# A change to a kernel

A Trainium2 kernel in raw Bass for eight cores. Each change is traced through the code before it is run; then its result is given, and at the end why.

## The inputs

From the reference program:

~~~python
D_MODEL = 1024
BATCH = 1
SEQ = 1024
DEPTH = 1
N_HEADS = 8
HEAD_DIM = 64
ATTN_WIDTH = N_HEADS * HEAD_DIM
IDX_HEADS = 8
IDX_DIM = 64
IDX_SCALE = (IDX_HEADS ** -0.5) * (IDX_DIM ** -0.5)
TOPK_MAX = 256
Q_BLOCK = 128
POOL_WINDOWS = (2, 4, 8, 16)
POOL_GROUPS = len(POOL_WINDOWS)
POOL_WIDTH = 512
POOL_GROUP_WIDTH = POOL_WIDTH // POOL_GROUPS
N_BRANCHES = 2
D_FF = -(-8 * D_MODEL // (3 * 256)) * 256
RMS_EPS = 1e-6
NEG_BIG = -1e30
IN_COLS = (ATTN_WIDTH, HEAD_DIM, HEAD_DIM, IDX_HEADS * IDX_DIM, IDX_DIM, IDX_HEADS,
           POOL_WIDTH, N_BRANCHES * D_MODEL)
D_IN = int(sum(IN_COLS))
IN_SPLITS = [int(c) for c in np.cumsum(IN_COLS)[:-1]]
kernel_name = "hybrid_dsa_pool_gated_block"
_drawn_inputs = setup_inputs
def setup_inputs(seed: int = 0) -> dict:
    key = jax.random.key(seed)
    ks = jax.random.split(key, 16)
    f32 = jnp.float32
    def w(k, shape, fan_in):
        return jax.random.normal(k, shape, f32) * (fan_in ** -0.5)
    def gain(k, shape):
        return 1.0 + 0.02 * jax.random.normal(k, shape, f32)
    L = DEPTH
    return {
        "x": jax.random.normal(ks[0], (BATCH, SEQ, D_MODEL), f32),
        "norm_mix": gain(ks[1], (L, D_MODEL)),
        "w_in": w(ks[2], (L, D_MODEL, D_IN), D_MODEL),
        "q_norm": gain(ks[3], (L, HEAD_DIM)),
        "k_norm": gain(ks[4], (L, HEAD_DIM)),
        "w_pool_group": w(ks[5], (L, POOL_GROUPS, POOL_GROUP_WIDTH, POOL_GROUP_WIDTH), POOL_GROUP_WIDTH),
        "pool_scale": gain(ks[6], (L, POOL_WIDTH)),
        "w_branch_attn": w(ks[7], (L, ATTN_WIDTH, D_MODEL), ATTN_WIDTH),
        "w_branch_pool": w(ks[8], (L, POOL_WIDTH, D_MODEL), POOL_WIDTH),
        "w_out": w(ks[9], (L, D_MODEL, D_MODEL), D_MODEL),
        "norm_ffn": gain(ks[10], (L, D_MODEL)),
        "w_ffn_gate": w(ks[11], (L, D_MODEL, D_FF), D_MODEL),
        "w_ffn_up": w(ks[12], (L, D_MODEL, D_FF), D_MODEL),
        "w_ffn_down": w(ks[13], (L, D_FF, D_MODEL), D_FF),
    }
def setup_inputs(seed=0):
    import zlib
    import numpy as np
    out = dict(_drawn_inputs(seed))
    spreads = {}
    factors = {'q_norm': 8.0, 'k_norm': 8.0, 'pool_scale': 5.833, 'norm_ffn': 4.348}
    for name, (base, spread) in spreads.items():
        noise = np.random.default_rng([zlib.crc32(name.encode()), seed]).standard_normal(out[name].shape)
        drawn = base * np.exp(spread * noise) if base else spread * noise
        out[name] = __import__('jax').numpy.asarray(drawn.astype(out[name].dtype))
    for name, factor in factors.items():
        out[name] = (out[name] * factor).astype(out[name].dtype)
    return out
~~~

## The kernel

This version passes the check below. Parts that the changes do not touch are left out, as marked.

~~~python
from contextlib import ExitStack
import numpy as np
import concourse.bass as bass
from concourse import mybir
F32 = mybir.dt.float32
F32R = mybir.dt.float32r
F16 = mybir.dt.float16
BF16 = mybir.dt.bfloat16
I32 = mybir.dt.int32
U8 = mybir.dt.uint8
ALU = mybir.AluOpType
ACT = mybir.ActivationFunctionType
AX = mybir.AxisListType
CORES = 8
P = 128
S = 1024
D = 1024
KD = D // P
HALF = 512
HD = 64
NH = 8
IH = 8
AW = NH * HD
KA = AW // P
POOL_WINDOWS = (2, 4, 8, 16)
G = len(POOL_WINDOWS)
NT = S // P
F = 2816
FB = 256
NB = F // FB
KEEP = 256
RMS_EPS = 1e-6
IDX_SCALE = (IH ** -0.5) * (HD ** -0.5)
SLOPES = [2.0 ** (-8.0 * (h + 1) / NH) for h in range(NH)]
MASKED = -3.0e38
# ... lines 36 to 39 left out
QUARTER = HALF // 2
ONE_STEP = 1.25 * 2.0 ** -24
K = 4
RUN = P // K
HALO = max(POOL_WINDOWS)
BEFORE = K * HALO
EXT = BEFORE + P
# ... lines 47 to 54 stand in the diff
FIRST_GROUP = 1 + max(u for u, (_, g) in enumerate(UNITS) if g == 0)
OUT_BANKS = (1, 3)
KEY_BANKS = (3, 0)
C_Q, C_K, C_V, C_QI = 0, AW, AW + HD, AW + 2 * HD
C_KI = C_QI + IH * HD
C_WI = C_KI + HD
C_U = C_WI + IH
C_GA = C_U + G * P
C_GP = C_GA + D
UNIT = 2048
EARLY = [f"{name}.{k}" for name in ("qi", "q", "u", "gp1", "gp0", "ga0", "ga1", "bp", "ba") for k in range(2)]
EARLY += [f"wo{j}.{k}" for k in range(2) for j in range(2)]
FFN = ["gu0.0", "gu0.1"]
for _b in range(NB):
    FFN += ([f"gu{_b + 1}.0", f"gu{_b + 1}.1"] if _b + 1 < NB else []) + [f"down{_b}"]
ITEMS = EARLY + FFN
AT = {name: n for n, name in enumerate(ITEMS)}
N_EARLY = len(EARLY)
RING = 11
# ... lines 74 to 76 left out
S_GAIN, S_GAIN2, S_GQ, S_GK, S_PSC, S_POS = 0, KD, 2 * KD, 2 * KD + 1, 2 * KD + 2, 2 * KD + 2 + G
N_SMALL = S_POS + 1
def hybrid_block(nc):
    def given(name, shape):
        return nc.dram_tensor(name, shape, F32, kind="ExternalInput").ap()
    x_tiles = given("x_tiles", [NT, P, KD * P])
    x_halo = given("x_halo", [K * HALO, D])
# ... lines 84 to 90 stand in the diff
    out = nc.dram_tensor("out", [P, D], F32, kind="ExternalOutput").ap()
    with ExitStack() as ctx:
# ... lines 93 to 98 stand in the diff
            return a
        ring_at = place["at"]
        ring = sb("ring", [P, RING, UNIT])
        after_ring = place["at"]
        place["at"] = ring_at
        ring_lo = sb("ring_lo", [P, RING, UNIT], F32R)
        assert place["at"] == after_ring
        ki_hi, ki_lo = sb("ki_hi", [P, S], F32R), sb("ki_lo", [P, S], F32R)
        qi_st = sb("qi_st", [P, IH, P], F32R)
        scores = sb("scores", [P, S])
# ... lines 109 to 113 left out
        high = sb("high", [P, HIGH, UNIT], F32R)
# ... lines 115 to 117 left out
        small = sb("small_sb", [P, N_SMALL])
        gq = sb("gq", [P, 1])
        inv_count = sb("inv_count_sb", [P, G, P])
        w_wi = sb("w_wi_sb", [P, KD, IH])
        w_group = sb("w_group_sb", [P, G, P])
        kv_nat = sb("kv_nat", [P, NT, 2 * HD])
        ki_dup = sb("ki_dup", [P, NT, 2, HD])
        h_at = place["at"]
# ... lines 126 to 132 stand in the diff
        reached = sb("reached", [P, S], U8, 1)
        g_at = place["at"]
        g_pool, g_attn = sb("g_pool", [P, D]), sb("g_attn", [P, D])
        after_g = place["at"]
# ... lines 137 to 144 left out
        own_hi, own_lo = sb("own_hi", [P, KD, P], F32R), sb("own_lo", [P, KD, P], F32R)
        assert place["at"] == after_own
        place["at"] = g_at
        gate_hi1 = sb("gate_hi1", [P, UNIT], F32R)
        assert place["at"] == after_g
        place["at"] = after_own
        ms, rs = sb("ms", [P, NT + 1]), sb("rs", [P, NT + 1])
        ssq2 = sb("ssq2", [P, 1])
        ss_rows, ms_rows, rs_rows = sb("ss_rows", [P, 2]), sb("ms_rows", [P, 2]), sb("rs_rows", [P, 2])
# ... lines 154 to 159 stand in the diff
        signs, still_needed, step = sb("signs", [P, 1]), sb("still_needed", [P, 1]), sb("step", [P, 1])
        kept_from = sb("kept_from", [P, 1])
        negative, threshold = (sb(name, [P, 1], I32) for name in ("negative", "threshold"))
        kss, krs = sb("kss", [P, NT]), sb("krs", [P, NT])
        qss, qrs = sb("qss", [P, NH]), sb("qrs", [P, NH])
        row_max, neg_max = sb("row_max", [P, len(UNITS)]), sb("neg_max", [P, len(UNITS)])
        row_sum, row_inv = sb("row_sum", [P, len(UNITS)]), sb("row_inv", [P, len(UNITS)])
        heads_out = sb("heads_out", [P, 2, HD])
# ... lines 168 to 174 stand in the diff
        place["at"] = shared
        kn = sb("kn", [P, NT, 2, HD])
        relu = sb("relu", [P, len(SCORE_BANKS), HALF])
        q_nat, q_s = sb("q_nat", [P, AW]), sb("q_s", [P, NH, 2, HD])
# ... lines 179 to 183 left out
        place["at"] = max(place["at"], shared + 4 * (2 * S + 2 * NT * HG * P + KA * P + UNIT))
# ... lines 185 to 189 left out
        probs_t = sb("probs_t", [P, HG * 2, NT, P])
# ... lines 191 to 206 left out
        h2_f = sb("h2_f", [P, KD, P])
        h2_hi, h2_lo = sb("h2_hi", [P, KD, P], F32R), sb("h2_lo", [P, KD, P], F32R)
# ... lines 209 to 218 left out
        junk_k = sb("junk_k", [P, NT, HD])
# ... lines 220 to 222 left out
        ps = ctx.enter_context(nc.psum_tensor("ps", [P, 8, HALF], F32))
        def pair(b):
            return ps[:, b:b + 2, :].rearrange("p b n -> p (b n)")
        def turned(u):
            return pair(4) if UNITS[u][0] > 1 else ps[:, 4 + u % 2 if u else 6, :]
        def sums_at(t):
# ... lines 229 to 236 stand in the diff
        weights_used, key_done, sq_done, small_landed = sem("weights_used"), sem("key_done"), sem("sq_done"), sem("small_landed")
        key_landed = [sem(f"key_landed{k}") for k in range(4)]
        rows_landed = [sem(f"rows_landed{j}") for j in range(2)]
        wi_landed, own_landed = sem("wi_landed"), sem("own_landed")
        count_landed, group_landed, y_done, y_stored = sem("count_landed"), sem("group_landed"), sem("y_done"), sem("y_stored")
        set_up, ones_ready, iota_done, ident_ready = sem("set_up"), sem("ones_ready"), sem("iota_done"), sem("ident_ready")
        ms_done, rs_done, rowsq_done = sem("ms_done"), sem("rs_done"), sem("rowsq_done")
        rowscaled_done, rowturn_done = sem("rowscaled_done"), sem("rowturn_done")
        msrows_done, rsrows_done, mark_ready, kv_done = sem("msrows_done"), sem("rsrows_done"), sem("mark_ready"), sem("kv_done")
# ... lines 246 to 252 left out
        kih_done, sqr_done, qih_done = sem("kih_done"), sem("sqr_done"), sem("qih_done")
        is_done, acc_done, relu_done, gq_done = sem("is_done"), sem("acc_done"), sem("relu_done"), sem("gq_done")
# ... lines 255 to 261 left out
        wi_done, qil_done, widx_done, kil_done = sem("wi_done"), sem("qil_done"), sem("widx_done"), sem("kil_done")
        spread_done, bias_done, qk_done, attn_done = sem("spread_done"), sem("bias_done"), sem("qk_done"), sem("attn_done")
        ba_first, merged_done, t2_done, lo_done = sem("ba_first"), sem("merged_done"), sem("t2_done"), sem("lo_done")
        h2l_done, actl_done, y_first, masks_done = sem("h2l_done"), sem("actl_done"), sem("y_first"), sem("masks_done")
# ... lines 266 to 272 stand in the diff
        lastlo_done = sem("lastlo_done")
        lg_done, ri_done, gated_done = sem("lg_done"), sem("ri_done"), sem("gated_done")
        engines = ctx.enter_context(nc.Block())
        def landed(eng, n):
            eng.wait_ge(w_landed[n % RING], 16 * (n // RING + 1))
        def tile_landed(eng, t, quarter):
            if t == 0:
                eng.wait_ge(first_landed[quarter], 16)
            elif quarter == 0:
# ... lines 282 to 284 left out
        def wide(name):
            return chunks(ring[:, AT[name] % RING, :], 4)
        def deep(name):
            return chunks(ring[:, AT[name] % RING, :], 2)
        @engines.sync
        def _(sp):
            def load_tile(t):
                if t >= 4:
                    sp.wait_ge(key_done, t - 3)
                    sp.wait_ge(sq_done, t - 3)
                sp.dma_start(x_t[:, t % 4, :, :], chunks(x_tiles[t], KD)).then_inc(x_landed[t % 4], 16)
            def load_unit(n):
# ... lines 297 to 305 stand in the diff
            load_tile(3)
            sp.dma_start(m_pool[0:K * HALO, :], x_halo).then_inc(rows_landed[1], 16)
            for t in range(4, NT):
# ... lines 309 to 311 left out
            sp.dma_start(w_wi[:], w_wi_in).then_inc(wi_landed, 16)
            load_unit(2)
            load_unit(3)
            sp.dma_start(inv_count[:].rearrange("p g n -> p (g n)"),
                         inv_count_in.broadcast_to([P, G * P])).then_inc(count_landed, 16)
            sp.dma_start(w_group[:], w_group_in).then_inc(group_landed, 16)
            for n in range(4, len(ITEMS)):
                load_unit(n)
                if n == AT["ga1.1"] + RING:
                    sp.wait_ge(weights_used, AT["ga1.1"] + 1)
                    sp.dma_start(x_own[:], x_rows).then_inc(own_landed, 16)
            for j in range(2):
                sp.wait_ge(y_done, j + 1)
                sp.dma_start(out[:, j * HALF:(j + 1) * HALF], y[:, j * HALF:(j + 1) * HALF]).then_inc(y_stored, 16)
            sp.wait_ge(y_stored, 32)
        @engines.gpsimd
        def _(pool):
# ... lines 329 to 331 left out
            pool.iota(key_minus_row[:], [[1, S]], base=0, channel_multiplier=0,
                      allow_small_or_imprecise_dtypes=True).then_inc(iota_done, 1)
# ... lines 334 to 336 left out
            def tile_norm(t):
                pool.wait_ge(ms_done, t + 1)
                pool.tensor_tensor(rs[:, t:t + 1], ms[:, t:t + 1], minus_half[:, 0:1], ALU.pow).then_inc(rs_done, 1)
            def rows_norm(j):
                n = ROW_PARTS[j]
                pool.wait_ge(rowsq_done, j + 1)
                pool.tensor_scalar(ms_rows[0:n, j:j + 1], ss_rows[0:n, j:j + 1], 1.0 / D, RMS_EPS, ALU.mult, ALU.add).then_inc(msrows_done, 1)
                pool.wait_ge(msrows_done, j + 1)
                pool.tensor_tensor(rs_rows[0:n, j:j + 1], ms_rows[0:n, j:j + 1], minus_half[0:n, 0:1], ALU.pow).then_inc(rsrows_done, 1)
            for t in range(NT):
                tile_norm(t)
# ... lines 348 to 353 stand in the diff
            pool.wait_ge(kms_done, 1)
            pool.tensor_tensor(krs[:], kss[:], minus_half[:, 0:NT], ALU.pow).then_inc(krs_done, 1)
            pool.wait_ge(krs_done, 1)
# ... lines 357 to 364 stand in the diff
                landed(pool, AT[SPLIT[n]])
                pool.tensor_copy(gate_hi[n], ring[:, slot, :]).then_inc(gateh_done, 1)
                pool.wait_ge(gateh_done, n + 1)
                pool.tensor_tensor(ring_lo[:, slot, :], ring[:, slot, :], gate_hi[n].bitcast(F32), ALU.subtract).then_inc(gatel_done, 1)
            pool.wait_ge(is_done, len(INDEXED))
            gate_parts(0)
            pool.wait_ge(qnat_done, 2)
            pool.tensor_tensor(q_sq[:].rearrange("p g n -> p (g n)"), q_nat[:], q_nat[:], ALU.mult).then_inc(qsq_done, 1)
            pool.wait_ge(qsq_done, 1)
            heads = chunks(q_sq[:].rearrange("p g n -> p (g n)"), NH)
            width = HD // 2
            while width > 1:
                pool.tensor_tensor(heads[:, :, 0:width], heads[:, :, 0:width], heads[:, :, width:2 * width], ALU.add).then_inc(qsum_done, 1)
                pool.wait_ge(qsum_done, HD.bit_length() - width.bit_length())
                width //= 2
            pool.tensor_tensor(qss[:], heads[:, :, 0], heads[:, :, 1], ALU.add).then_inc(qsum_done, 1)
            pool.wait_ge(qsum_done, HD.bit_length() - 1)
            pool.tensor_scalar(qss[:], qss[:], 1.0 / HD, RMS_EPS, ALU.mult, ALU.add).then_inc(qms_done, 1)
# ... lines 383 to 385 left out
            for o in range(2):
                pool.tensor_tensor(q_s[:, :, o, :], chunks(q_nat[:], NH), qrs[:].unsqueeze(2).broadcast_to([P, NH, HD]),
                                   ALU.mult).then_inc(qs_done, 1)
# ... lines 389 to 391 left out
            for g, w in enumerate(POOL_WINDOWS):
                pool.wait_ge(upad_done, 2 * (g + 1))
                src, d, k, at = u_pad[:, g], 1, 0, HALO - w
                while d < w:
                    pool.tensor_tensor(win[k][:, :, at + 2 * d - 1:], src[:, :, at + 2 * d - 1:],
                                       src[:, :, at + d - 1:HALO + RUN - d], ALU.add).then_inc(win_done, 1)
# ... lines 398 to 400 left out
                pool.tensor_tensor(src[:, :, HALO:], src[:, :, HALO:], chunks(inv_count[:, g, :], K),
                                   ALU.mult).then_inc(win_done, 1)
                sums += 1
                pool.wait_ge(win_done, sums)
                pool.tensor_tensor(chunks(pooled[:, g, :], K), src[:, :, HALO:], u_pad[:, g, :, HALO:],
                                   ALU.subtract).then_inc(pooled_done, 1)
                pool.wait_ge(pooled_done, g + 1)
            for half in range(2):
# ... lines 409 to 411 left out
                pool.tensor_tensor(k_lo[:, cols], k_f[:, cols], k_hi[:, cols].bitcast(F32), ALU.subtract).then_inc(kl_done, 1)
# ... lines 413 to 415 left out
            pool.tensor_tensor(q_st[HD:P], q_f[HD:P], q_st[HD:P].bitcast(F32), ALU.subtract).then_inc(ql_done, 1)
            def output_parts(n):
# ... lines 418 to 421 left out
                pool.tensor_tensor(ring_lo[:, slot, :], ring[:, slot, :], wo_hi[n].bitcast(F32), ALU.subtract).then_inc(wol_done, 1)
# ... lines 423 to 429 left out
            for j in range(2):
                cols = slice(j * HALF, (j + 1) * HALF)
                pool.wait_ge(bpool_done, j + 1)
                pool.tensor_tensor(m_pool[:, cols], m_pool[:, cols], g_pool[:, cols], ALU.mult).then_inc(mpool_done, 1)
# ... lines 434 to 437 left out
            pool.tensor_tensor(rs[:, NT:NT + 1], ms[:, NT:NT + 1], minus_half[:, 0:1], ALU.pow).then_inc(rs2_done, 1)
            f = len(FFN) - 1
            slot, part = (N_EARLY + f) % RING, slice(0, UNIT // 2)
            pool.wait_ge(hi_done, f + 1)
            pool.tensor_tensor(ring_lo[:, slot, part], ring[:, slot, part], high[:, (f + 2) % HIGH, part].bitcast(F32),
                               ALU.subtract).then_inc(lastlo_done, 1)
        @engines.scalar
        def _(act):
            def key_out(t):
                act.wait_ge(key_done, t + 1)
                act.wait_ge(rs_done, t + 1)
                src, norm = ps[:, 4 + t % 4, :], rs[:, t:t + 1]
                act.activation(kv_nat[:, t, :], src[:, 0:2 * HD], ACT.Copy, scale=norm).then_inc(kv_done, 1)
# ... lines 451 to 454 left out
            def index_keys(half):
                act.wait_ge(kit_done, 4 * (half + 1))
                act.activation(ki_hi[:, half * HALF:(half + 1) * HALF], ps[:, 2 + half, :], ACT.Copy).then_inc(kih_done, 1)
            for j in range(4):
                act.dma_start(x_t[:, 0, 2 * j:2 * j + 2, :], chunks(x_tiles[0], KD)[:, 2 * j:2 * j + 2]).then_inc(first_landed[j], 16)
# ... lines 460 to 478 left out
            def index_queries(b):
                act.wait_ge(qi_made, b + 1) if b < IH // 2 - 1 else used(act, "qi.1")
                for o in range(2):
                    rows = slice(o * HD, (o + 1) * HD)
                    act.activation(qi_st[rows, 2 * b + o, :], ps[rows, QI_BANKS[b], 0:P], ACT.Copy).then_inc(qih_done, 1)
# ... lines 484 to 487 left out
            for i in range(len(INDEXED)):
                if i in QUERIES_AT:
                    index_queries(QUERIES_AT[i])
                act.wait_ge(is_done, i + 1)
                if i >= len(SCORE_BANKS):
                    act.wait_ge(acc_done, i - len(SCORE_BANKS) + 1)
                act.activation(relu[:, i % len(SCORE_BANKS), :], ps[:, SCORE_BANKS[i % len(SCORE_BANKS)], :],
                               ACT.Relu).then_inc(relu_done, 1)
            def keys_high(half, cols):
                act.wait_ge(kt_done, half + 1)
                act.activation(k_hi[:, half * HALF + cols.start:half * HALF + cols.stop], ps[:, KEY_BANKS[half], cols], ACT.Copy,
                               scale=small[:, S_GK:S_GK + 1]).then_inc(kh_done, 1)
            def keys_full(half, cols):
                act.activation(k_f[:, half * HALF + cols.start:half * HALF + cols.stop], ps[:, KEY_BANKS[half], cols], ACT.Copy,
                               scale=small[:, S_GK:S_GK + 1]).then_inc(kf_done, 1)
# ... lines 503 to 516 left out
            def pad_rows(g):
                act.wait_ge(u_first, 1) if g < 2 else used(act, "u.1")
                act.activation(u_pad[:, g, :, HALO:], chunks(padded(g)[:, BEFORE:], K), ACT.Copy).then_inc(upad_done, 1)
# ... lines 520 to 524 left out
            def queries_high(half):
                act.wait_ge(qt_done, 1)
                act.wait_ge(gq_done, 1)
                heads, src = queries(half)
                act.activation(q_st[:, :, heads, :], src, ACT.Copy, scale=gq[:]).then_inc(qh_done, 1)
            def queries_full(half):
                heads, src = queries(half)
                act.activation(q_f[HD:P, :, heads, :], src[HD:P], ACT.Copy, scale=gq[HD:P, :]).then_inc(qf_done, 1)
# ... lines 533 to 537 left out
            def pool_map(g):
                act.wait_ge(group_done, 1)
                act.activation(pool_t[:, g, :], ps[:, 2, g * P:(g + 1) * P], ACT.Copy,
                               scale=small[:, S_PSC + g:S_PSC + g + 1]).then_inc(pt_done, 1)
# ... lines 542 to 566 left out
            act.wait_ge(kept_done, 2)
# ... lines 568 to 573 left out
            def branch_pool(j):
                act.wait_ge(bp_first, 1) if j == 0 else used(act, "bp.1")
                act.activation(m_pool[:, j * HALF:(j + 1) * HALF], ps[:, 6 + j, :], ACT.Copy).then_inc(bpool_done, 1)
# ... lines 577 to 582 left out
            def probs_out(u):
# ... lines 584 to 587 left out
                act.activation(probs_t[:, u % 4, 0:n, :], chunks(turned(u)[:, 0:n * P], n), ACT.Copy).then_inc(probst_done, 1)
# ... lines 589 to 606 left out
            for j in range(2):
                act.wait_ge(mt_done, j + 1)
                act.activation(merged_hi[:, 4 * j:4 * j + 4, :], chunks(ps[:, 2 * j, :], 4), ACT.Copy).then_inc(mergedt_done, 1)
# ... lines 610 to 617 left out
            act.activation(ms[:, NT:NT + 1], ssq2[:], ACT.Copy, scale=1.0 / D, bias=RMS_EPS).then_inc(ms2_done, 1)
            act.activation(warm[:], ones[:, 0:1], ACT.Silu)
            rounded = HIGH
            for b in range(NB):
# ... lines 622 to 626 left out
                act.activation(silu[:, b % 2, :], ps[:, 2 + b % 2, 0:FB], ACT.Silu, scale=rs[:, NT:NT + 1]).then_inc(silu_done, 1)
# ... lines 628 to 633 left out
                act.activation(act_hi[:, b % 2, :, :], chunks(ps[:, 4 + b % 2, 0:2 * P], 2), ACT.Copy).then_inc(acth_done, 1)
# ... lines 635 to 639 left out
        def _(pe):
# ... lines 641 to 704 left out
            def turn_rows(j):
# ... lines 706 to 708 left out
                for c in range(KD):
                    dst = ps[:, 3, c * n:(c + 1) * n] if j else ps[:, 1 + c // 4, (c % 4) * P:(c % 4 + 1) * P]
# ... lines 711 to 738 left out
            pe.wait_ge(ms_done, NT)
            def index_queries(b):
                if b == 1:
                    pe.wait_ge(kv_done, 3 * (NT - 1))
                if b == 2:
                    pe.wait_ge(kil_done, 1)
                last = narrow("qi", ps[:, QI_BANKS[b], 0:P], slice(b * P, (b + 1) * P), own, b == IH // 2 - 1)
                if b < IH // 2 - 1:
                    last.then_inc(qi_made, 1)
            index_queries(0)
            turn_index_key(NT - 3)
            turn_index_key(NT - 2)
            pe.wait_ge(wi_landed, 16)
            for c in range(KD):
                last = nc.tensor.matmul(ps[:, 1, 0:IH], own(c), w_wi[:, c, :], start=c == 0, stop=c == KD - 1)
            last.then_inc(wi_done, 1)
            turn_index_key(NT - 1)
# ... lines 756 to 761 left out
                    last.then_inc(kt_done, 1)
            pe.wait_ge(kv_done, 3 * NT)
            for i, (h, half) in enumerate(INDEXED):
# ... lines 765 to 781 stand in the diff
            turn_keys()
            for g in range(G):
                at = BEFORE - K * POOL_WINDOWS[g]
                last = narrow("u", ps[:, 7 - g // 2, (g % 2) * EXT + at:(g % 2 + 1) * EXT], slice(g * P, (g + 1) * P),
# ... lines 786 to 814 left out
            def distances(u):
                pe.wait_ge(bias_done, 1 if keys_of(u) <= HALF else 2)
# ... lines 817 to 840 left out
            def turn_heads(u):
                pe.wait_ge(scaled_done, u + 1)
                nc.tensor.transpose(ps[0:HD, 6 + u % 2, P:2 * P], heads_out[:, u % 2, :], ident[:]).then_inc(turned_done, 1)
# ... lines 844 to 883 left out
            branch("ba", OUT_BANKS[0], 0, attn_chunk, slice(2, 4)).then_inc(ba_first, 1)
            branch("ba", OUT_BANKS[1], 1, attn_chunk, slice(2, 4))
            def turn_merged(j):
                pe.wait_ge(merged_done, j + 1)
                turn(ps[:, 2 * j, :], merged[:, j * HALF:(j + 1) * HALF], 4).then_inc(mt_done, 1)
            def output(j, k, between=None):
# ... lines 890 to 894 left out
                dst = ps[:, 4 + j, :]
                for c in range(4):
                    if c == 2 and between is not None:
                        turn_x2(between)
                    nc.tensor.matmul(dst, merged_hi[:, 4 * k + c, :], hi[:, c, :], start=k == 0 and c == 0, stop=False)
                    nc.tensor.matmul(dst, merged_hi[:, 4 * k + c, :], lo[:, c, :], start=False, stop=False)
                pe.wait_ge(mergedl_done, k + 1)
                for c in range(4):
                    last = nc.tensor.matmul(dst, merged_lo[:, 4 * k + c, :], hi[:, c, :], start=False, stop=k == 1 and c == 3)
                last.then_inc(weights_used, 1)
            def turn_x2(j):
                pe.wait_ge(x2_done, j + 1)
                turn(ps[:, j, :], x_own[:, j * HALF:(j + 1) * HALF], 4).then_inc(t2_done, 1)
# ... lines 908 to 913 left out
            def three(dst, s_hi, s_lo, m_hi, m_lo, first, last):
                nc.tensor.matmul(dst, s_hi, m_hi, start=first, stop=False)
                nc.tensor.matmul(dst, s_hi, m_lo, start=False, stop=False)
                return nc.tensor.matmul(dst, s_lo, m_hi, start=False, stop=last)
# ... lines 918 to 924 stand in the diff
            def gate_up(b, k):
                if b >= 2 and k == 0:
                    pe.wait_ge(act_done, b - 1)
# ... lines 928 to 930 left out
                dst = ps[:, 2 + b % 2, :]
                for c in range(4):
                    if b == k == 0 and c == 2:
                        turn_x2(1)
                    nc.tensor.matmul(dst, h2_hi[:, 4 * k + c, :], hi[:, c, :], start=k == 0 and c == 0, stop=False)
                    nc.tensor.matmul(dst, h2_hi[:, 4 * k + c, :], lo[:, c, :], start=False, stop=False)
                if b == 0:
                    pe.wait_ge(h2l_done, k + 1)
                for c in range(4):
                    last = nc.tensor.matmul(dst, h2_lo[:, 4 * k + c, :], hi[:, c, :], start=False, stop=k == 1 and c == 3)
# ... lines 941 to 947 left out
            def down(b, halves=(0, 1)):
                hi, lo = parts(f"down{b}", 2)
                pe.wait_ge(acth_done, b + 1)
# ... lines 951 to 956 stand in the diff
                    if j == 0 and b == NB - 1:
                        last.then_inc(y_first, 1)
                if 1 in halves:
# ... lines 960 to 962 left out
            for b in range(NB):
                if b + 1 < NB:
                    gate_up(b + 1, 0)
                turn_act(b)
                if b + 1 < NB:
                    gate_up(b + 1, 1)
                if b == NB - 1:
                    down(b - 1, (1,))
                down(b, (0,) if b == NB - 2 else (0, 1))
        @engines.vector
        def _(dve):
            def minus(dst, a, b):
# ... lines 975 to 991 stand in the diff
            for t in range(NT):
                dve.wait_ge(sq_done, t + 1)
                if t >= 2:
# ... lines 995 to 1000 stand in the diff
                    nc.vector.tensor_scalar(row_tiles[j][0:n, :], row_tiles[j][0:n, :], rs_rows[0:n, j:j + 1], None,
                                            ALU.mult).then_inc(rowscaled_done, 1)
                if t >= 1:
                    mean(t - 1)
                if t == 5:
                    dve.wait_ge(rowturn_done, 1)
                    for half in range(2):
                        part = slice(4 * half, 4 * half + 4)
                        nc.vector.tensor_tensor(h_t[:, part, BEFORE:], chunks(ps[:, 1 + half, :], 4), gain(S_GAIN + 4 * half, 4, P),
                                                ALU.mult).then_inc(ht_done, 1)
                if t == 6:
                    dve.wait_ge(rowturn_done, 2)
                    nc.vector.tensor_tensor(h_t[:, :, 0:BEFORE], chunks(ps[:, 3, :], KD), gain(S_GAIN, KD, K * HALO),
                                            ALU.mult).then_inc(ht_done, 1)
            mean(NT - 1)
            dve.wait_ge(masks_done, 2)
            nc.vector.scalar_tensor_tensor(key_minus_row[:], scores[:], PENALTY / MASKED, key_minus_row[:], ALU.mult,
                                           ALU.add).then_inc(masks_done, 1)
            dve.wait_ge(ident_ready, 1)
            for h in range(NH):
                nc.vector.tensor_scalar(spread[:, :, h, :], chunks(ident[:], K), SLOPES[h], None, ALU.mult).then_inc(spread_done, 1)
            def index_keys(half):
                cols = slice(half * HALF, (half + 1) * HALF)
                dve.wait_ge(kih_done, half + 1)
                minus(ki_lo[:, cols], ps[:, 2 + half, :], ki_hi[:, cols].bitcast(F32)).then_inc(kil_done, 1)
            def index_queries(b):
                for o in range(2):
                    rows, other = slice(o * HD, (o + 1) * HD), slice((1 - o) * HD, (2 - o) * HD)
                    dve.wait_ge(qih_done, 2 * b + o + 1)
                    minus(qi_st[other, 2 * b + o, :], ps[rows, QI_BANKS[b], 0:P],
                          qi_st[rows, 2 * b + o, :].bitcast(F32)).then_inc(qil_done, 1)
            index_keys(0)
# ... lines 1033 to 1057 stand in the diff
            nc.vector.tensor_scalar(threshold[:], negative[:], 1 << TOP_BIT, None, ALU.bitwise_xor).then_inc(threshold_done, 1)
            dve.wait_ge(mark_ready, 1)
            for n, b in enumerate(range(TOP_BIT, -1, -1), 1):
                dve.wait_ge(threshold_done, n)
                count_reached(threshold[:].bitcast(F32), ALU.is_ge, counts, n + 1, slice(0, SPLIT_COLS),
                              (S - SPLIT_COLS - 2 * KEEP) / 2)
                dve.wait_ge(signs_counted, n)
                nc.vector.tensor_scalar(flip_mark, signs[:], 0.5, counts[:], ALU.mult, ALU.is_gt).then_inc(flips_done, 1)
# ... lines 1066 to 1070 left out
            count_reached(threshold[:].bitcast(F32), ALU.is_gt, above, TOP_BIT + 3)
            dve.wait_ge(step_done, 1)
            nc.vector.scalar_tensor_tensor(kept_from[:], above[:], float(KEEP), step[:], ALU.is_ge, ALU.mult).then_inc(kept_done, 1)
            dve.wait_ge(kept_done, 1)
            nc.vector.tensor_tensor(kept_from[:], threshold[:].bitcast(F32), kept_from[:], ALU.add).then_inc(kept_done, 1)
            dve.wait_ge(kept_done, 2)
            nc.vector.tensor_scalar(equal[:], scores[:], kept_from[:], None, ALU.is_equal).then_inc(select_step, 1)
            dve.wait_ge(select_step, 1)
            nc.vector.tensor_tensor_scan(rank[:], equal[:], equal[:], 0.0, ALU.add, ALU.max).then_inc(select_step, 1)
            dve.wait_ge(select_step, 2)
            dve.wait_ge(needed_done, 1)
            nc.vector.scalar_tensor_tensor(above[:], rank[:, S - 1:S], 0.5, still_needed[:], ALU.mult, ALU.add).then_inc(select_step, 1)
            dve.wait_ge(select_step, 3)
            for half in range(2):
                cols = slice(half * HALF, (half + 1) * HALF)
                nc.vector.scalar_tensor_tensor(rank[:, cols], rank[:, cols], above[:], sign_out[:, cols], ALU.is_gt,
                                               ALU.add).then_inc(select_step, 1)
# ... lines 1088 to 1090 left out
            def row_maximum(u):
# ... lines 1092 to 1094 left out
                nc.vector.tensor_scalar(neg_max[:, u:u + 1], row_max[:, u:u + 1], -1.0, None, ALU.mult).then_inc(nm_done, 1)
# ... lines 1096 to 1098 left out
            def scaled(u):
                dve.wait_ge(pv_done, u + 1)
                dve.wait_ge(ri_done, u + 1)
                nc.vector.tensor_scalar(heads_out[:, u % 2, :], ps[:, 6 + u % 2, 0:HD], row_inv[:, u:u + 1], None,
                                        ALU.mult).then_inc(scaled_done, 1)
# ... lines 1104 to 1123 left out
            def remainder(f, cols=slice(0, UNIT)):
                slot = (N_EARLY + f) % RING
                dve.wait_ge(hi_done, f + 1)
                minus(ring_lo[:, slot, cols], ring[:, slot, cols], high[:, (f + 2) % HIGH, cols].bitcast(F32)).then_inc(lo_done, 1)
            remainder(0)
            def merged_low(j):
                part = slice(4 * j, 4 * j + 4)
                dve.wait_ge(mergedt_done, j + 1)
                minus(merged_lo[:, part, :], chunks(ps[:, 2 * j, :], 4), merged_hi[:, part, :].bitcast(F32)).then_inc(mergedl_done, 1)
            dve.wait_ge(gattn_done, 3)
            for j in range(2):
                cols = slice(j * HALF, (j + 1) * HALF)
                dve.wait_ge(ba_first, 1) if j == 0 else used(dve, "ba.1")
                nc.vector.tensor_tensor(merged[:, cols], ps[:, OUT_BANKS[j], :], g_attn[:, cols], ALU.mult).then_inc(gated_done, 1)
                dve.wait_ge(gated_done, j + 1)
                dve.wait_ge(mpool_done, j + 1)
                nc.vector.tensor_tensor(merged[:, cols], merged[:, cols], m_pool[:, cols], ALU.add).then_inc(merged_done, 1)
# ... lines 1141 to 1146 left out
            def with_residual(j):
                cols = slice(j * HALF, (j + 1) * HALF)
                used(dve, f"wo{j}.1")
                nc.vector.tensor_tensor(x_own[:, cols], ps[:, 4 + j, :], x_own[:, cols], ALU.add).then_inc(x2_done, 1)
            def h2_full(j):
                dve.wait_ge(t2_done, j + 1)
                nc.vector.tensor_tensor(h2_f[:, 4 * j:4 * j + 4, :], chunks(ps[:, j, :], 4), gain(S_GAIN2 + 4 * j, 4, P),
                                        ALU.mult).then_inc(h2f_done, 1)
            def h2_low(j):
                part = slice(4 * j, 4 * j + 4)
                dve.wait_ge(h2h_done, j + 1)
                minus(h2_lo[:, part, :], h2_f[:, part, :], h2_hi[:, part, :].bitcast(F32)).then_inc(h2l_done, 1)
# ... lines 1159 to 1164 left out
            remainder(3)
            taken = HIGH
            dve.wait_ge(rs2_done, 1)
            for b in range(NB):
                if b == NB - 1:
                    remainder(len(FFN) - 1, slice(UNIT // 2, 3 * UNIT // 4))
                dve.wait_ge(silu_done, b + 1)
                if b >= 2:
                    dve.wait_ge(actturn_done, b - 1)
                nc.vector.scalar_tensor_tensor(act_nat[:, b % 2, :], ps[:, 2 + b % 2, FB:2 * FB], rs[:, NT:NT + 1],
                                               silu[:, b % 2, :], ALU.mult, ALU.mult).then_inc(act_done, 1)
# ... lines 1176 to 1188 stand in the diff
                        taken += 1
            for j in range(2):
                cols = slice(j * HALF, (j + 1) * HALF)
                dve.wait_ge(y_first, 1) if j == 0 else used(dve, FFN[-1])
                nc.vector.tensor_tensor(y[:, cols], ps[:, 6 + j, :], x_own[:, cols], ALU.add).then_inc(y_done, 1)
def chunked(w):
    return np.ascontiguousarray(w.reshape(-1, P, w.shape[1]).transpose(1, 0, 2))
def kernel(x, norm_mix, w_in, q_norm, k_norm, w_pool_group, pool_scale, w_branch_attn, w_branch_pool, w_out,
# ... lines 1197 to 1199 left out
    rows = np.asarray(x)[0]
    w = np.asarray(w_in)[0]
    gate, up, down = np.asarray(w_ffn_gate)[0], np.asarray(w_ffn_up)[0], np.asarray(w_ffn_down)[0]
    cols = {"qi": w[:, C_QI:C_QI + IH * HD], "q": w[:, C_Q:C_Q + AW], "u": w[:, C_U:C_U + G * P],
            "bp": np.asarray(w_branch_pool)[0], "ba": np.asarray(w_branch_attn)[0]}
    for j in range(2):
        cols[f"gp{j}"] = w[:, C_GP + j * HALF:C_GP + (j + 1) * HALF]
        cols[f"ga{j}"] = w[:, C_GA + j * HALF:C_GA + (j + 1) * HALF]
        cols[f"wo{j}"] = np.asarray(w_out)[0][:, j * HALF:(j + 1) * HALF]
    for b in range(NB):
        cols[f"gu{b}"] = np.concatenate([gate[:, b * FB:(b + 1) * FB], up[:, b * FB:(b + 1) * FB]], axis=1)
    units = {f"down{b}": chunked(down[b * FB:(b + 1) * FB]).reshape(P, UNIT) for b in range(NB)}
    for name, a in cols.items():
        for k in range(2):
            n = a.shape[0] // 2
# ... lines 1215 to 1221 stand in the diff
    }
    padded = np.concatenate([np.zeros((HALO, D), rows.dtype), rows])
    twice = [np.concatenate([np.asarray(a)[0]] * 2).reshape(P, 1) for a in (q_norm, k_norm)]
    in_maps, owns = [], []
    for core in range(CORES):
        starts = [k * (S // K) + core * RUN for k in range(K)]
        own = np.concatenate([np.arange(at, at + RUN) for at in starts])
        halos = np.concatenate([padded[[at + j for at in starts]] for j in range(HALO)])
        owns.append(own)
        counts = [1.0 / np.minimum(own + 1, width) for width in POOL_WINDOWS]
        in_maps.append(dict(
            shared,
            x_halo=np.ascontiguousarray(halos),
            x_rows=np.ascontiguousarray(rows[own]),
            inv_count=np.concatenate(counts).astype(np.float32).reshape(1, G * P),
            small=np.ascontiguousarray(np.concatenate(
                [np.asarray(norm_mix)[0].reshape(KD, P).T, np.asarray(norm_ffn)[0].reshape(KD, P).T, twice[0], twice[1],
                 np.asarray(pool_scale)[0].reshape(G, P).T, own.astype(np.float32).reshape(P, 1)], axis=1))))
# ... lines 1240 to 1242 left out
    y = np.empty_like(rows)
    for core in range(CORES):
        y[owns[core]] = res.results[core]["out"]
    return y.reshape(1, S, D)
~~~

## The check

Each version is built for the chip and then run in the instruction-level simulator with its race detector on. The run must end, and the outputs must be finite and agree with the reference within bounds. A version can fail by a data race, a semaphore race, a deadlock, NaN or inf, wrong values, a read of memory that it has not written, or a refusal by the build. The simulator fills memory that was never written with NaN and refuses most reads of bytes that still belong to an earlier tile.

## Change 1, to the kernel above

~~~diff
--- before.py
+++ after.py
@@ -47,8 +47,9 @@
 ROW_PARTS = (P, BEFORE)
 QI_BANKS = (0, 6, 2, 7)
 SCORE_BANKS = (4, 5, 1, 0)
-INDEXED = [(h, half) for b in range(IH // 2) for half in range(2) for h in (2 * b, 2 * b + 1)]
-QUERIES_AT = {4 * b - 2: b for b in range(1, IH // 2)}
+INDEXED = [item for b in range(IH // 2) for item in ((2 * b, 0), (2 * b + 1, 0), (2 * b, 1))]
+QUERIES_AT = {3 * b - 1: b for b in range(1, IH // 2)}
+LATE = P // 2
 HG = 2
 HPG = NH // HG
 UNITS = [(1, 0), (3, 0), (2, 0), (0, 0), (3, 1), (2, 1), (1, 1), (0, 1)]
@@ -84,7 +85,7 @@
     x_rows = given("x_rows", [P, D])
     small_in = given("small", [P, N_SMALL])
     inv_count_in = given("inv_count", [1, G * P])
-    w_key_in = given("w_key", [P, KD, 3 * HD])
+    w_key_in = given("w_key", [P, KD + KD * 3 * HD])
     w_wi_in = given("w_wi", [P, KD, IH])
     w_group_in = given("w_group", [P, G, P])
     w_ring = given("w_ring", [len(ITEMS), P, UNIT])
@@ -93,6 +94,8 @@
         def sem(name):
             return ctx.enter_context(nc.semaphore(name))
         place = {"at": (nc.sbuf_base + 63) // 64 * 64}
+        def chunks(ap, n):
+            return ap.rearrange("p (c n) -> p c n", c=n)
         def sb(name, shape, dt=F32, size=4):
             a = nc.alloc_sbuf_tensor_at(name, shape, dt, offset=place["at"])
             place["at"] += (size * int(np.prod(shape[1:])) + 31) // 32 * 32
@@ -126,7 +129,12 @@
         h_t = sb("h_t", [P, KD, EXT])
         key_minus_row = sb("key_minus_row", [P, S])
         after_h = place["at"]
+        bias_at = place["at"]
         bias = sb("bias", [P, S], F32R)
+        after_bias = place["at"]
+        place["at"] = bias_at
+        late_sums = sb("late_sums", [P, HALF])
+        place["at"] = after_bias
         match_at = place["at"]
         equal, rank = sb("equal", [P, S], F16, 2), sb("rank", [P, S], F16, 2)
         after_match = place["at"]
@@ -154,6 +162,8 @@
         row_tiles = (x_own, m_pool)
         minus_half = sb("minus_half", [P, NH])
         w_idx = sb("w_idx", [P, IH])
+        w_late = sb("w_late", [P, IH // 2])
+        qi_late = sb("qi_late", [P, IH // 2, P], F32R)
         flip_word = sb("flip_word", [P, 1], I32)
         flip_mark = flip_word[:].bitcast(U8)[:, 1:2]
         counts, above = sb("counts", [P, 1]), sb("above", [P, 1])
@@ -168,7 +178,8 @@
         warm = sb("warm", [P, 1])
         shared = place["at"]
         x_t = sb("x_t", [P, 4, KD, P])
-        w_key = sb("w_key_sb", [P, KD, 3 * HD])
+        w_key_all = sb("w_key_sb", [P, KD + KD * 3 * HD])
+        w_key = chunks(w_key_all[:, KD:], KD)
         x_sq = sb("x_sq", [P, 2, KD * P])
         x_sqr = sb("x_sqr", [P, 2, P])
         key_end = place["at"]
@@ -229,8 +240,6 @@
             return ps[:, 4 + t % 4, 3 * HD:3 * HD + 1] if t < NT - 1 else ps[:, 0, 0:1]
         def keys_of(u):
             return 2 * P * (UNITS[u][0] + 1)
-        def chunks(ap, n):
-            return ap.rearrange("p (c n) -> p c n", c=n)
         w_landed = [sem(f"w_landed{k}") for k in range(RING)]
         x_landed = [sem(f"x_landed{k}") for k in range(4)]
         first_landed = [sem(f"first_landed{k}") for k in range(4)]
@@ -266,7 +275,8 @@
         counted, flips_done, threshold_done, select_step = sem("counted"), sem("flips_done"), sem("threshold_done"), sem("select_step")
         signs_counted = sem("signs_counted")
         signs_done, needed_done, step_done = sem("signs_done"), sem("needed_done"), sem("step_done")
-        kept_done, qi_made = sem("kept_done"), sem("qi_made")
+        kept_done, qi_made, late_ready = sem("kept_done"), sem("qi_made"), sem("late_ready")
+        qilate_done = sem("qilate_done")
         scaled_done, turned_done, woh_done, wol_done, mergedl_done = sem("scaled_done"), sem("turned_done"), sem("woh_done"), sem("wol_done"), sem("mergedl_done")
         ownhi_done, ownlo_done = sem("ownhi_done"), sem("ownlo_done")
         gateh_done, gatel_done = sem("gateh_done"), sem("gatel_done")
@@ -297,9 +307,10 @@
                 if n >= RING:
                     sp.wait_ge(weights_used, n - RING + 1)
                 sp.dma_start(ring[:, n % RING, :], w_ring[n]).then_inc(w_landed[n % RING], 16)
+            for j in range(4):
+                part = slice(KD + 6 * j * HD if j else 0, KD + 6 * (j + 1) * HD)
+                sp.dma_start(w_key_all[:, part], w_key_in[:, part]).then_inc(key_landed[j], 16)
             sp.dma_start(small[:], small_in).then_inc(small_landed, 16)
-            for j in range(4):
-                sp.dma_start(w_key[:, 2 * j:2 * j + 2], w_key_in[:, 2 * j:2 * j + 2]).then_inc(key_landed[j], 16)
             load_tile(1)
             load_tile(2)
             sp.dma_start(x_own[:], x_rows).then_inc(rows_landed[0], 16)
@@ -348,6 +359,18 @@
                 if t < 2:
                     rows_norm(t)
             pool.memset(flip_word[:], 1 << (MARK - 1)).then_inc(mark_ready, 1)
+            pool.wait_ge(masks_done, 2)
+            pool.tensor_copy(late_sums[:], scores[:, HALF:]).then_inc(late_ready, 1)
+            pool.wait_ge(rs_done, NT)
+            pool.wait_ge(mark_ready, 1)
+            pool.wait_ge(late_ready, 1)
+            pool.memset(late_sums[0:LATE, :], 0.0).then_inc(late_ready, 1)
+            pool.wait_ge(late_ready, 2)
+            def late_queries(b):
+                pool.wait_ge(qih_done, 2 * b + 2)
+                pool.wait_ge(qil_done, 2 * b + 2)
+                pool.tensor_copy(chunks(qi_late[:, b, :], 2), qi_st[:, 2 * b:2 * b + 2, LATE:]).then_inc(qilate_done, 1)
+            late_queries(0)
             pool.wait_ge(kv_done, 3 * NT)
             pool.wait_ge(key_done, NT)
             pool.tensor_scalar(kss[:], kss[:], 1.0 / HD, RMS_EPS, ALU.mult, ALU.add).then_inc(kms_done, 1)
@@ -357,8 +380,10 @@
             for o in range(2):
                 pool.tensor_tensor(kn[:, :, o, :], kv_nat[:, :, 0:HD], krs[:].unsqueeze(2).broadcast_to([P, NT, HD]),
                                    ALU.mult).then_inc(kn_done, 1)
+            for b in range(1, IH // 2):
+                late_queries(b)
             pool.wait_ge(ownhi_done, 1)
-            pool.wait_ge(acc_done, len(INDEXED))
+            pool.wait_ge(acc_done, len(INDEXED) + 1)
             pool.tensor_tensor(own_lo[:], h_t[:, :, BEFORE:], own_hi[:].bitcast(F32), ALU.subtract).then_inc(ownlo_done, 1)
             def gate_parts(n):
                 slot = AT[SPLIT[n]] % RING
@@ -765,17 +790,20 @@
                 if i in QUERIES_AT:
                     index_queries(QUERIES_AT[i])
                 if i == 2:
-                    pe.wait_ge(widx_done, 1)
-                pe.wait_ge(qih_done, h + 1)
-                pe.wait_ge(qil_done, h + 1)
+                    pe.wait_ge(widx_done, 3)
+                pe.wait_ge(qih_done, h + half + 1)
+                pe.wait_ge(qil_done, h + half + 1)
                 pe.wait_ge(kih_done, half + 1)
                 pe.wait_ge(kil_done, half + 1)
                 if i >= len(SCORE_BANKS):
                     pe.wait_ge(relu_done, i - len(SCORE_BANKS) + 1)
                 cols = slice(half * HALF, (half + 1) * HALF)
                 dst = ps[:, SCORE_BANKS[i % len(SCORE_BANKS)], :]
-                nc.tensor.matmul(dst, qi_st[:, h, :], ki_hi[:, cols], start=True, stop=False)
-                nc.tensor.matmul(dst, qi_st[:, h, :], ki_lo[:, cols], start=False, stop=True).then_inc(is_done, 1)
+                if half:
+                    pe.wait_ge(qilate_done, h // 2 + 1)
+                rows = qi_late[:, h // 2, :] if half else qi_st[:, h, :]
+                nc.tensor.matmul(dst, rows, ki_hi[:, cols], start=True, stop=False)
+                nc.tensor.matmul(dst, rows, ki_lo[:, cols], start=False, stop=True).then_inc(is_done, 1)
             pe.wait_ge(qil_done, IH)
             streamed("q", ps[:, 2, :], own)
             pe.wait_ge(relu_done, len(INDEXED))
@@ -918,7 +946,7 @@
             def parts(name, n):
                 f = AT[name] - N_EARLY
                 pe.wait_ge(hi_done, f + 1)
-                pe.wait_ge(lo_done, f + 1 if f < len(FFN) - 1 else f + 2)
+                pe.wait_ge(lo_done, f + 1)
                 if f == len(FFN) - 1:
                     pe.wait_ge(lastlo_done, 1)
                 return chunks(high[:, (f + 2) % HIGH, :], n), chunks(ring_lo[:, AT[name] % RING, :], n)
@@ -951,6 +979,8 @@
                 pe.wait_ge(actl_done, b + 1)
                 for j in halves:
                     cols = slice(j * HALF, (j + 1) * HALF)
+                    if j and b == NB - 1:
+                        pe.wait_ge(lo_done, len(FFN) + 1)
                     for c in range(2):
                         last = three(ps[:, 6 + j, :], act_hi[:, b % 2, c, :], act_lo[:, b % 2, c, :], hi[:, c, cols],
                                      lo[:, c, cols], b == 0 and c == 0, b == NB - 1 and c == 1)
@@ -975,17 +1005,19 @@
                 return nc.vector.tensor_tensor(dst, a, b, ALU.subtract)
             def gain(at, c, n):
                 return small[:, at:at + c].unsqueeze(2).broadcast_to([P, c, n])
-            dve.wait_ge(small_landed, 16)
-            nc.vector.tensor_scalar(gq[:], small[:, S_GQ:S_GQ + 1], HD ** -0.5, None, ALU.mult).then_inc(gq_done, 1)
-            dve.wait_ge(iota_done, 1)
-            nc.vector.tensor_scalar(key_minus_row[:], key_minus_row[:], small[:, S_POS:S_POS + 1], None,
-                                    ALU.subtract).then_inc(masks_done, 1)
-            dve.wait_ge(masks_done, 1)
-            nc.vector.tensor_scalar(scores[:], key_minus_row[:], 0.0, MASKED, ALU.is_gt, ALU.mult).then_inc(masks_done, 1)
             for j in range(4):
                 dve.wait_ge(key_landed[j], 16)
-                nc.vector.tensor_tensor(w_key[:, 2 * j:2 * j + 2], w_key[:, 2 * j:2 * j + 2], gain(S_GAIN + 2 * j, 2, 3 * HD),
+                nc.vector.tensor_tensor(w_key[:, 2 * j:2 * j + 2], w_key[:, 2 * j:2 * j + 2],
+                                        w_key_all[:, 2 * j:2 * j + 2].unsqueeze(2).broadcast_to([P, 2, 3 * HD]),
                                         ALU.mult).then_inc(wkg_done, 1)
+            def masks():
+                dve.wait_ge(small_landed, 16)
+                nc.vector.tensor_scalar(gq[:], small[:, S_GQ:S_GQ + 1], HD ** -0.5, None, ALU.mult).then_inc(gq_done, 1)
+                dve.wait_ge(iota_done, 1)
+                nc.vector.tensor_scalar(key_minus_row[:], key_minus_row[:], small[:, S_POS:S_POS + 1], None,
+                                        ALU.subtract).then_inc(masks_done, 1)
+                dve.wait_ge(masks_done, 1)
+                nc.vector.tensor_scalar(scores[:], key_minus_row[:], 0.0, MASKED, ALU.is_gt, ALU.mult).then_inc(masks_done, 1)
             def mean(t):
                 dve.wait_ge(ssq_done, t + 1)
                 nc.vector.tensor_scalar(ms[:, t:t + 1], sums_at(t), 1.0 / D, RMS_EPS, ALU.mult, ALU.add).then_inc(ms_done, 1)
@@ -995,6 +1027,8 @@
                     dve.wait_ge(ssq_done, t - 1)
                 nc.vector.tensor_reduce(x_sqr[:, t % 2, :], chunks(x_sq[:, t % 2, :], KD).rearrange("p c n -> p n c"),
                                         AX.X, ALU.add).then_inc(sqr_done, 1)
+                if t == 0:
+                    masks()
                 if t in (3, 4):
                     j, n = t - 3, ROW_PARTS[t - 3]
                     dve.wait_ge(rsrows_done, j + 1)
@@ -1033,25 +1067,33 @@
             index_queries(0)
             dve.wait_ge(wi_done, 1)
             nc.vector.tensor_scalar(w_idx[:], ps[:, 1, 0:IH], IDX_SCALE, None, ALU.mult).then_inc(widx_done, 1)
+            for o in range(2):
+                nc.vector.tensor_scalar(w_late[o * LATE:(o + 1) * LATE, :],
+                                        ps[LATE:, 1, 0:IH].rearrange("p (b o) -> p o b", o=2)[:, o], IDX_SCALE, None,
+                                        ALU.mult).then_inc(widx_done, 1)
             index_keys(1)
-            dve.wait_ge(widx_done, 1)
+            dve.wait_ge(widx_done, 3)
             dve.wait_ge(masks_done, 3)
             summed = [0, 0]
             for i, (h, half) in enumerate(INDEXED):
                 if i in QUERIES_AT:
                     index_queries(QUERIES_AT[i])
-                cols = slice(half * HALF, (half + 1) * HALF)
                 dve.wait_ge(relu_done, i + 1)
                 if summed[half]:
                     dve.wait_ge(acc_done, summed[half])
-                nc.vector.scalar_tensor_tensor(scores[:, cols], relu[:, i % len(SCORE_BANKS), :], w_idx[:, h:h + 1], scores[:, cols],
+                elif half:
+                    dve.wait_ge(late_ready, 2)
+                into, weight = (late_sums[:], w_late[:, h // 2:h // 2 + 1]) if half else (scores[:, 0:HALF], w_idx[:, h:h + 1])
+                nc.vector.scalar_tensor_tensor(into, relu[:, i % len(SCORE_BANKS), :], weight, into,
                                                ALU.mult, ALU.add).then_inc(acc_done, 1)
                 summed[half] = i + 1
+            dve.wait_ge(acc_done, len(INDEXED))
+            nc.vector.tensor_tensor(scores[LATE:, HALF:], late_sums[LATE:, :], late_sums[0:LATE, :], ALU.add).then_inc(acc_done, 1)
             def count_reached(value, compare, into, n, cols=slice(0, S), first=0.0):
                 nc.vector.tensor_scalar(reached[:, cols], scores[:, cols], value, first, compare, ALU.add,
                                         accum_out=into[:]).then_inc(counted, 1)
                 dve.wait_ge(counted, n)
-            dve.wait_ge(acc_done, len(INDEXED))
+            dve.wait_ge(acc_done, len(INDEXED) + 1)
             count_reached(0.0, ALU.is_ge, counts, 1)
             nc.vector.tensor_scalar(negative[:], counts[:], float(KEEP), -1.0, ALU.is_lt, ALU.mult).then_inc(flips_done, 1)
             dve.wait_ge(flips_done, 1)
@@ -1176,13 +1218,13 @@
                 if taken < len(FFN) - 1:
                     remainder(taken)
                     taken += 1
-                if b == NB - 1:
-                    remainder(len(FFN) - 1, slice(3 * UNIT // 4, UNIT))
                 dve.wait_ge(acth_done, b + 1)
                 if b >= 2:
                     used(dve, f"down{b - 2}")
                 minus(act_lo[:, b % 2, :, :], chunks(ps[:, 4 + b % 2, 0:2 * P], 2),
                       act_hi[:, b % 2, :, :].bitcast(F32)).then_inc(actl_done, 1)
+                if b == NB - 1:
+                    remainder(len(FFN) - 1, slice(3 * UNIT // 4, UNIT))
                 for _ in range(2):
                     if taken < len(FFN) - 1:
                         remainder(taken)
@@ -1215,7 +1257,9 @@
             units[f"{name}.{k}"] = chunked(a[k * n:(k + 1) * n]).reshape(P, UNIT)
     shared = {
         "x_tiles": np.stack([chunked(rows[t * P:(t + 1) * P].T).reshape(P, KD * P) for t in range(NT)]),
-        "w_key": chunked(np.concatenate([w[:, C_K:C_K + 2 * HD], w[:, C_KI:C_KI + HD]], axis=1)),
+        "w_key": np.concatenate(
+            [np.asarray(norm_mix)[0].reshape(KD, P).T,
+             chunked(np.concatenate([w[:, C_K:C_K + 2 * HD], w[:, C_KI:C_KI + HD]], axis=1)).reshape(P, -1)], axis=1),
         "w_wi": chunked(w[:, C_WI:C_WI + IH]),
         "w_group": np.ascontiguousarray(np.asarray(w_pool_group)[0].transpose(1, 0, 2)),
         "w_ring": np.stack([units[name] for name in ITEMS]),
~~~

### Trace

1. Hunks in order.
 - INDEXED becomes 12 items: (0,0),(1,0),(0,1),(2,0),… . QUERIES_AT is {2:1, 5:2, 8:3}, and LATE is 64.
 - `w_key_in` grows by KD gain columns. `chunks` moves up.
 - `late_sums` [P,512] takes the place of `bias`. `w_late` and `qi_late` are new, and so is `w_key_all`.
 - Semaphores `late_ready` and `qilate_done` are new.
 - SP loads the key weights before `small`.
 - Pool fills `late_sums` and copies late queries. `own_lo` waits for 13 sums.
 - PE uses `qi_late` for half 1.
 - `parts` and `down` split the last `lo_done` wait.
 - DVE moves the masks, writes `w_late`, sums into `late_sums` and folds the two halves with one add.
 - DVE's last remainder moves after `act_lo`.
 - The host packs norm_mix into `w_key`.

2. Do the packed weights line up? The width is 8 + 8·192 = 1544. The slices are j=0: 0..392, j=1: 392..776, j=2: 776..1160, j=3: 1160..1544. `w_key = chunks(w_key_all[:, KD:], KD)` gives [P,8,192], so part j holds chunks 2j and 2j+1. The gain columns 0..7 all arrive with part 0, and DVE passes `key_landed[0]` before any j. The host places `norm_mix` reshaped (KD,P).T in those columns, the same values as S_GAIN held. The DVE multiply takes two SBUF inputs, both starting at partition 0. This is sound.

3. Is `small` read before its wait now that the masks moved? `masks()` waits `small_landed` 16 at t=0. The printed DVE readers outside `masks()`, `gain(S_GAIN…)` at t=5 and t=6 and `gain(S_GAIN2…)` in `h2_full`, come later in the same queue. Other readers' waits in the left-out lines cannot be checked. `masks()` needs only `iota_done` from Pool, which Pool issues before `tile_norm(0)`, so no cycle arises. `mean(0)` follows at t=1, and Pool's `tile_norm(0)` merely waits longer.

4. Is skipping the late keys for rows 0..63 right? Rows start at k·256 + core·32 in runs of 32. Rows 0..63 (k=0,1) have positions at most 511, so keys 512 and up are masked for them. `scores[0:64, HALF:]` keeps its masked value. `qi_late[:, b]` holds head 2b in columns 0..63 and head 2b+1 in 64..127, so output partitions 0..63 are head 2b and 64..127 are head 2b+1, each for own rows 64..127. `w_late[o*64:(o+1)*64]` reads `ps[64:,1]` rearranged `(b o) -> o b`, column 2b+o. The weights match the heads. The initial sums are zero in partitions 0..63 and the mask in 64..127. The arithmetic of the fold is right.

5. Who orders `late_sums`? Pool waits `masks_done` 2, copies the late half of scores (`late_ready` 1), waits 1, clears partitions 0..63 (`late_ready` 2). DVE's first half-1 trip, i=2, waits `late_ready` 2. Later trips wait `acc_done`, `summed[half]`: i=5 waits 3. DVE reads scores for `masks_done` 3, and that read beside Pool's read is harmless. DVE's later write to `scores[LATE:, HALF:]` follows the `late_ready` wait. The first write of `bias` itself is in left-out lines; its printed consumer `distances` is after `bias_done`.

6. Can the query copies deadlock? At i=2 PE makes block 1 into bank 6, then waits `widx_done` 3, qih 2, qil 2 and `qilate_done` 1. Pool's `late_queries(0)` needs qih 2 and qil 2, which come from ACT and DVE before their loops. DVE's three `widx_done` increments need `wi_done` only. At i=5 `qilate_done` 2 is needed: Pool does `late_queries(1)` after the kv work, which needs `kv_done` 24 and `key_done` 8, both before the score loop on PE. It also needs qih 4 and qil 4, done at ACT's and DVE's i=2 from block 1, already issued by PE. At i=11, (6,1), `qilate_done` 4 needs qih 8 and qil 8 from trip 8. The order holds.

7. Banks: i=2 uses bank 1, which held the `wi` sums. `widx_done` 3 covers all three DVE reads. i=3 uses bank 0, which held query block 0; qih and qil waits for h=2 exceed 2. i=4 waits `relu_done` 1. No clash is found.

8. The FFN tail: the last unit is f = 32, as len(FFN) = 33. `lo_done` reaches 33 with columns 1024..1535, that is c=1, j=0; c=0 is covered by `lastlo_done`. For j=1, `down` waits 34, the last quarter. On DVE that quarter now follows `act_lo`, which waits `acth_done`; `actl_done` is incremented before it, so PE can proceed to j=0 and no circle forms.

9. Operand legality of the new instructions. `w_late` takes one PSUM input at partition 64 and writes SBUF at 0 or 64; it has no second SBUF tensor. The accumulating `scalar_tensor_tensor` has relu, `late_sums` and the weight all starting at partition 0. Pool's copy reads and writes partition 0 in SBUF. Pool's memset is SBUF only.

10. The fold remains: `nc.vector.tensor_tensor(scores[LATE:, HALF:], late_sums[LATE:, :], late_sums[0:LATE, :], ALU.add)`. Both inputs are SBUF tensors; in0 starts at partition 64 (quadrant 2), in1 at partition 0 (quadrant 0). Does anything permit it? The Trainium skill, on VectorE, says that the compiler back end compares the start partitions of the SBUF inputs of `tensor_tensor` and refuses the instruction with NCC_IBIR297 when they differ. Here 64 differs from 0, on every schedule. The printed passing code's cross-half subtraction in `index_queries` takes one input from `ps`, so it has only one SBUF start and is not such a case.

11. Would the fold hang if it were built? The next DVE work waits `acc_done` 13, which the fold itself increments, so no later instruction is exposed to it. A hang is closed by `dve.wait_ge(acc_done, len(INDEXED) + 1)`. The refusal is not closed by a wait, since it concerns operands.

12. Space: about 2 KiB is added for `qi_late`, and two small items of 32 bytes each. The total cannot be formed from the printed lines.

13. Weighing: ordering, counts, banks and arithmetic hold in the printed lines. The one fault is the fold's two SBUF inputs at partitions 64 and 0, met at the build before anything runs. The remaining doubt is whether the build used here applies that check. The forecast is a refusal by the build.

Verdict before the run: the build refuses it (chance of passing: 22 in 100).

### Result

The version passed the check.

## Why change 1 passed

A near version failed with a data race:

~~~text
RaceCondition: Serialization hazard (Pool instruction with Q7 core 4 reading SBUF partitions 64-79 then Pool instruction with Q7 core 0 reading SBUF partitions 64-79): the earlier instruction is Pool instruction #22 and engine Pool is only synchronized with Pool instructions through #19 when the current instruction issues; two Q7 cores both reading, or both writing, the same 16 SBUF partitions at the same time can corrupt data and hang the Pool engine (seen on trn2 hardware). Make the Pool engine wait for the earlier instruction's completion before it issues the current one.
Earlier instruction:
[cut]
~~~

From that version to this one:

~~~diff
--- before.py
+++ after.py
@@ -360,7 +360,11 @@
                     rows_norm(t)
             pool.memset(flip_word[:], 1 << (MARK - 1)).then_inc(mark_ready, 1)
+            pool.wait_ge(masks_done, 2)
+            pool.tensor_copy(late_sums[:], scores[:, HALF:]).then_inc(late_ready, 1)
+            pool.wait_ge(rs_done, NT)
+            pool.wait_ge(mark_ready, 1)
+            pool.wait_ge(late_ready, 1)
             pool.memset(late_sums[0:LATE, :], 0.0).then_inc(late_ready, 1)
-            pool.wait_ge(masks_done, 2)
-            pool.tensor_copy(late_sums[LATE:, :], scores[LATE:, HALF:]).then_inc(late_ready, 1)
+            pool.wait_ge(late_ready, 2)
             def late_queries(b):
                 pool.wait_ge(qih_done, 2 * b + 2)
~~~

The riskiest place is Pool's filling of `late_sums`. The message states the rule: two Q7 cores must not both read, or both write, the same 16 partitions without an ordering wait. Cores are counted from the operand's start partition.

In the near version `late_sums[LATE:, :], scores[LATE:, HALF:]` starts at partition 64, so core 0 reads partitions 64-79. An earlier instruction starting at 0 has core 4 reading them. The cut message does not name #22. It likely is the last `tile_norm` power, since the memsets between read no tile. `masks_done` 2 comes from DVE and did not order that read.

Here `pool.tensor_copy(late_sums[:], scores[:, HALF:])` starts at 0, so each core meets the partitions it has in the neighbouring full-height instructions. The memset and `late_queries` operands also start at 0. In addition, `rs_done` NT, `mark_ready` 1 and `late_ready` 1 stand before the memset, and `late_ready` 2 before the next copy. The realigned copy alone removes the reported pair. Whether it would pass without the added waits is not run.

The values stay right because the memset follows the copy and clears partitions 0 to 63, which the copy has just filled.

On a chip. No chip run of this version is shown, and a pass in the simulator leaves that open.

The trace in hindsight. Step 10 went wrong. It took the refusal of `late_sums[LATE:, :], late_sums[0:LATE, :]` as certain on every schedule. The skill page does say that the compiler back end refuses a `tensor_tensor` whose SBUF inputs start at 64 and 0, with NCC_IBIR297, but this check's build accepted the instruction. The result shows that this build did not refuse it. Step 13 named this doubt, yet kept the forecast. Step 11 is right on the hang: the wait on `acc_done` 13 orders the fold before the next DVE instruction.

Steps 5 and 9 passed over Pool's own order. They noted "reads and writes partition 0" as legality only, and never asked which core serves which partitions, or why `rs_done`, `mark_ready` and `late_ready` are waited on by the engine that increments them. Those waits and the start at 0 in the printed lines showed where the risk lay.

To carry over. When a change adds Pool instructions, compare their start partitions with those of earlier ones not yet known complete: where both read, or both write, the same 16 partitions, a different start can give these to another Q7 core, and the pair then needs a completion wait or an explicit drain. Treat a back-end refusal stated on a skill page as a risk, not a certainty, for a build of unknown checks.
